# A change to a kernel

A Trainium2 kernel in raw Bass. Each change is traced through the code before it is run; then its result is given, and at the end why.

## The inputs

From the reference program:

~~~python
D_MODEL = 1024
BATCH = 1
SEQ = 512
DEPTH = 1
CHUNK = 64
N_PREV_CHUNKS = 8
BAND_CHUNKS = N_PREV_CHUNKS + 1
N_HEADS = 16
HEAD_DIM = 64
D_ATTN = N_HEADS * HEAD_DIM
D_CONV = D_MODEL
CONV_WIDTH = 3
MAX_REL = 256
D_FF = 4 * D_MODEL
N_BRANCHES = 2
EPS = 1e-6
NEG_INF = -1e30
DEPTH_2 = 2
F32 = jnp.float32
N_MIXERS = 4
GRID_W = 64
MEM_LEN = 256
NORM_EPS = 1e-6
ATT_HEADS = 16
ATT_KV_HEADS = 4
ATT_HEAD_DIM = D_MODEL // ATT_HEADS
ATT_Q_W = ATT_HEADS * ATT_HEAD_DIM
ATT_KV_W = ATT_KV_HEADS * ATT_HEAD_DIM
ROPE_THETA = 10000.0
WINDOW = 128
ATT_BLOCK = 128
NA_ROWS_MAX = 8
NA_COLS = 16
NA_QCOLS = 16
NA_KCOLS = NA_QCOLS + NA_COLS
X_HEADS = 4
X_HEAD_DIM = 128
X_W = X_HEADS * X_HEAD_DIM
HG_KEY_DIM = 128
HG_HEADS = D_MODEL // HG_KEY_DIM
HG_VAL_DIM = D_MODEL // HG_HEADS
HG_W = HG_HEADS * HG_KEY_DIM
HG_CHUNK = 16
SSM_INNER = 2 * D_MODEL
SSM_HEAD_DIM = 64
SSM_HEADS = SSM_INNER // SSM_HEAD_DIM
SSM_GROUPS = 8
SSM_HEADS_PER_GROUP = SSM_HEADS // SSM_GROUPS
def setup_inputs(seed=0):
    out = dict(first_inputs(seed))
    for name, value in second_inputs(seed + 1).items():
        if name != "x":
            out[name + "_2"] = value
    return out
def setup_inputs(seed=0):
    import zlib
    import numpy as np
    out = dict(_drawn_inputs(seed))
    spreads = {}
    factors = {'q_norm_g': 8.0,
     'k_norm_g': 8.0,
     'conv_b': 4.901,
     'b_gate': 8.0,
     'mem_norm_g_2': 4.602,
     'a_sink_2': 8.0,
     'b_lb_logits_2': 60.632,
     'ffn_conv_b_2': 4.283,
     'b_norm_g_2': 8.0}
    for name, (base, spread) in spreads.items():
        noise = np.random.default_rng([zlib.crc32(name.encode()), seed]).standard_normal(out[name].shape)
        drawn = base * np.exp(spread * noise) if base else spread * noise
        out[name] = jnp.asarray(drawn.astype(out[name].dtype))
    for name, factor in factors.items():
        out[name] = (out[name] * factor).astype(out[name].dtype)
    return out
~~~

## The kernel

This version passes the check below. Parts that the changes do not touch are left out, as marked.

~~~python
import itertools
from contextlib import ExitStack
import numpy as np
import concourse.bass as bass
from concourse import mybir
F32 = mybir.dt.float32
F32R = mybir.dt.float32r
ALU = mybir.AluOpType
ACT = mybir.ActivationFunctionType
P = 128
T = 512
D = 1024
DT = D // P
BLOCKS = T // P
EPS = 1e-6
NEG = -1e30
# ... lines 17 to 19 left out
BANKS = 4
HEADS, HEAD_DIM, CHUNK, MAX_REL = 16, 64, 64, 256
# ... lines 22 to 24 left out
P_BUFS = 2 * (LOOK + 1)
# ... lines 26 to 28 left out
X_HEADS = 4
FF2 = 2816 // P
HG_HEADS, HG_CHUNK = 8, 16
CHUNKS = T // HG_CHUNK
BLOCK_CHUNKS = P // HG_CHUNK
TOKENS = ["q0", "q1", "k0", "k1", "v0", "v1"]
WIDE = {"ffn_in0": (4, 5, 6), "ffn_in1": (4, 5, 6), "b_in": (6, 5), "b_out": (4,)}
# ... lines 36 to 59 left out
CONST_W = _at
MASK_COLS = {}
_at = 0
for _name, _n in [(f"{d}{level}", P if level == 0 else P // 2) for d in "fb" for level in range(4)]:
# ... lines 64 to 69 stand in the diff
        self.first_slot, self.first_cb, self.prev = first_slot, first_cb, prev
        self.slots = cbs * kt // SLOT_TILES
        self.lead = name in LEAD
        self.free = None
# ... lines 74 to 79 left out
def place_accumulators(stages, names):
    last, turn = {}, 0
    for name in names:
        st = stages[name]
        st.banks, st.before = [], []
        for c in range(st.cbs):
            extra = BANKS <= c < BANKS + len(WIDE.get(name, ()))
            bank = WIDE[name][c - BANKS] if extra else turn % BANKS
            turn += not extra
            st.banks.append(bank)
            st.before.append(None if extra else last.get(bank))
            if not extra:
                last[bank] = (st, c)
class Order:
    def __init__(self, eng, own):
        self.eng, self.own, self.count, self.last = eng, own, {}, None
    def wait(self):
        if self.last is not None:
            self.eng.wait_ge(*self.last)
    def __call__(self, ins, sem=None):
        sem = self.own if sem is None else sem
# ... lines 101 to 106 left out
class Joined:
    def __init__(self, first, tiles, second):
        self.first, self.tiles, self.second = first, tiles, second
    def __getitem__(self, index):
        _, k, cols = index
        return self.first[:, k, cols] if k < self.tiles else self.second[:, k - self.tiles, cols]
class Unit:
    def __init__(self, q, k, width, bias, scale, sink, v, out_part, out_cols, last, dst, heads_bias=None):
        self.q, self.k, self.width, self.bias, self.scale, self.sink = q, k, width, bias, scale, sink
        self.v, self.out_part, self.out_cols, self.last, self.dst = v, out_part, out_cols, last, dst
        self.heads_bias = heads_bias
def build(nc, stream, x_in, mem_in, consts_in, rope_in, params_in, masks_in, ext_in, out):
# ... lines 119 to 128 left out
    with ExitStack() as ctx:
        def sem(name):
            return ctx.enter_context(nc.semaphore(name))
        KB = 1024
        base = (nc.sbuf_base + 63) // 64 * 64
        def sb(name, shape, offset, dtype=F32):
            return nc.alloc_sbuf_tensor_at(name, [P] + list(shape), dtype, offset=base + offset)
        w_raw = sb("w_raw", [RING, D], 0)
        w_lo = sb("w_lo", [RING, SLOT_TILES, P], 0, F32R)
        w_hi = sb("w_hi", [RING, SLOT_TILES, P], 24 * KB, F32R)
        x_res = sb("x_res", [DT, T], 48 * KB)
        h_hi = sb("h_hi", [DT, T], 64 * KB, F32R)
# ... lines 141 to 148 stand in the diff
        for name, n in [("zero", 1), ("k_g8", 1), ("half_gate_b", 16), ("lower", 16), ("one_less", 16), ("less_one", 16), ("eps_d", 1), ("eps_q", 1),
                        ("eps_v", 1), ("neg_sink", 16), ("neg_max", P_BUFS), ("row_sum", P_BUFS), ("sink_exp", P_BUFS), ("inv_sum", P_BUFS),
                        ("rms_tok", BLOCKS), ("rstd_tok", BLOCKS), ("eps_tok", BLOCKS),
                        ("head_sums", 16), ("head_root", 16), ("head_inv", 16), ("decay_f", CHUNKS), ("decay_b", CHUNKS),
                        ("block_f", BLOCKS), ("block_b", BLOCKS),
                        ("lb_exp", 32), ("root_warm", 1)]:
            small[name] = sb(name, [n], at)
            at += -(-4 * n // 32) * 32
        at = (at + 63) // 64 * 64
        rope = sb("rope", [2, T], at)
        ffn_tmp = sb("ffn_tmp", [2, T], at)
        at += 4 * KB
        rstd_in = sb("rstd_in", [T], at)
        at += 2 * KB
        arena = at
        assert base + arena + 96 * KB <= nc.sbuf_usable_end, (base + arena + 96 * KB, nc.sbuf_usable_end)
        def ar(name, shape, kb, dtype=F32):
            return sb(name, shape, arena + int(kb * KB), dtype)
# ... lines 167 to 189 left out
        up_hi, up_lo = Joined(x0_hi, 1, h_hi[:, 1:, :]), Joined(x0_lo, 1, h_lo[:, 1:, :])
        mem = ar("mem", [DT, MEM], 80)
        mem_k = [ar(f"mem_k{i}", [X_HEADS, MEM], 80 + 8 * i) for i in range(2)]
        mem_v = [ar(f"mem_v{i}", [MEM // P, X_HEADS * P], 84 + 8 * i) for i in range(2)]
# ... lines 194 to 200 stand in the diff
        xq = ar("xq", [X_HEADS, T], 48)
        probs2 = ar("probs2", [P_BUFS, T], 56)
        probs2_t = ar("probs2_t", [2, T], 68)
        y_all = sb("y_all", [DT, T], 64 * KB)
        hid_hi = ar("hid_hi", [FF2, T], 0, F32R)
        hid_lo = ar("hid_lo", [FF2, T], 44, F32R)
        hid_tmp = ar("hid_tmp", [FF2, T], 44)
# ... lines 208 to 221 stand in the diff
        end_f, end_b = ar("end_f", [3 * CHUNKS + 2], 93.5), ar("end_b", [3 * CHUNKS + 2], 95.5)
        def const(name, n=P):
            c = CONST_COLS[name]
            return consts[:, c:c + n]
# ... lines 226 to 229 left out
        ps_s = [ctx.enter_context(nc.psum_tensor(f"ps_s{i}", [P, T], F32)) for i in range(2)]
        ps_t = ctx.enter_context(nc.psum_tensor("ps_t", [P, T], F32))
        ps_o = ctx.enter_context(nc.psum_tensor("ps_o", [P, T], F32))
# ... lines 233 to 312 left out
        hg_k = [sem(f"hg_k{d}") for d in range(2)]
        hg_st = sem("hg_st")
        hg_ket = sem("hg_ket")
        hg_s = sem("hg_s")
# ... lines 317 to 342 left out
        for layer in range(2):
            for h in range(X_HEADS):
                for t in range(BLOCKS):
                    units_x[layer].append(Unit(
# ... lines 347 to 349 left out
                        dst=o2[:, h + (0 if layer else DT), :]))
# ... lines 351 to 377 left out
        def _(sp):
            sp.dma_start(w_raw[:, 0, :], stream[0]).then_inc(loaded[0], 16)
            for i, part in enumerate(map(slice, X_CUTS[:-1], X_CUTS[1:])):
                sp.dma_start(x_res[:, part, :], x_in[:, part, :]).then_inc(x_loaded[i], 16)
# ... lines 382 to 385 left out
            sp.dma_start(masks_f32[:], masks_in).then_inc(masks_loaded, 16)
# ... lines 387 to 396 left out
        def _(pool):
            def split(slot):
# ... lines 399 to 405 left out
                else:
                    hi_done, first = hi_made, 2 * (slot - len(ACT_SLOTS) * (slot > ACT_SLOTS[0]))
                    for half in (slice(0, D // 2), slice(D // 2, D)):
                        nc.gpsimd.tensor_copy(hi[:, half], raw[:, half]).then_inc(hi_made, 1)
# ... lines 410 to 425 left out
        def _(pe):
# ... lines 427 to 437 left out
            def three_passes(st, ps, s, t, x_hi, x_lo, k, cols, done=1):
# ... lines 439 to 441 left out
                mm = nc.tensor.matmul(ps, lo, x_hi[:, k, 0:cols], start=False, stop=(k == st.kt - 1))
                if t == SLOT_TILES - 1 and done:
                    mm.then_inc(slot_done, done)
# ... lines 445 to 534 left out
            def transpose_v(st, c, src, blocks=BLOCKS):
# ... lines 536 to 538 left out
                for b in range(blocks):
                    mm = nc.tensor.transpose(ps_t[:, b * P:(b + 1) * P], src[:, b * P:(b + 1) * P], const("ident"))
                mm.then_inc(vt_done, 1)
            def scores(units, j):
# ... lines 543 to 548 left out
                for b in range(blocks):
                    cols = slice(b * P, (b + 1) * P)
                    for i, u in enumerate(pair):
                        mm = nc.tensor.matmul(ps_s[i][:, cols], u.q, u.k[:, cols], start=True, stop=True)
                        if b == blocks - 1:
                            mm.then_inc(s_ready, 1)
            def attention(units, p, p_t, also, begun=0):
                u0 = n["unit"]
                def turn(i):
# ... lines 558 to 560 left out
                    src = p[:, (u0 + i) % P_BUFS, :]
                    for b in range(u.width // P):
                        mm = nc.tensor.transpose(ps_t[:, b * P:(b + 1) * P], src[:, b * P:(b + 1) * P], const("ident"))
                    mm.then_inc(pt_made, 1)
                def weigh(j):
# ... lines 566 to 572 left out
                    for b, i in order if rows < P else sorted(order, key=lambda at: at[1]):
                        u = pair[i]
                        mm = nc.tensor.matmul(ps_o[u.out_part:u.out_part + rows, u.out_cols[0]:u.out_cols[1]], u.v[b],
                                              p_t[:, (u0 + 2 * j + i) % 2, b * P:(b + 1) * P],
                                              start=(b == 0), stop=(b == blocks - 1))
                        if b == blocks - 1:
                            mm.then_inc(pv_done, 1)
# ... lines 580 to 595 left out
            def tokens(g, x_hi, x_lo, ready, then):
                st = stages[TOKENS[g]]
                for s in range(st.slots):
                    slot = st.first_slot + s
                    pe.wait_ge(split_made, slot + 1)
                    for b in range(BLOCKS):
# ... lines 602 to 604 left out
                        for half in range(2):
# ... lines 606 to 613 left out
                            mm = nc.tensor.matmul(out_, x_hi[:, k, cols], lo, start=False, stop=(k == st.kt - 1))
                        if b == BLOCKS - 1:
                            mm.then_inc(slot_done, 1)
                        elif s == st.slots - 1:
                            mm.then_inc(tok_made, 1)
                        then(s * BLOCKS + b)
            def first_sums(at):
# ... lines 621 to 624 left out
                if at == 13:
                    take_t(rms_tok_made, 1)
                    pe.wait_ge(rms_ready, 1)
                    for b in range(BLOCKS):
                        mm = nc.tensor.transpose(ps_t[:, b * P:(b + 1) * P], rms[:, b * P:(b + 1) * P], const("ident"))
                    mm.then_inc(rms_turned, 1)
            def turn_tokens(g, at):
                if at in (2, 4, 6, 8):
# ... lines 633 to 636 left out
                    for c in range(BANKS):
                        cols = slice(c * P, (c + 1) * P)
                        mm = nc.tensor.transpose(ps_t[:, cols], qk_tok[:, i % 2, cols], const("ident"))
                    mm.then_inc(qk_turned, 1)
# ... lines 641 to 661 left out
            for half in range(2):
                looped(stages[f"up{half}"], 4, up_hi, up_lo, ready=waits_for(h_ready, n["h"]), then=early_norm)
                looped(stages[f"down{half}"], 4, u_hi, u_lo, ready=waits_for(u_ready, half * HALF))
            n["h"] += DT
            def square_sums(src, last):
                for b in range(BLOCKS):
                    mm = nc.tensor.matmul(ps_t[:, b:b + 1], src[:, b * P:(b + 1) * P], const("ones")[:, 0:1],
# ... lines 669 to 674 left out
            def last_block(st, x_hi, x_lo, sq, then):
# ... lines 676 to 692 left out
                for b in range(BLOCKS):
                    mm = nc.tensor.matmul(ps_o[:, b * P:(b + 1) * P], rstd[:, b:b + 1].to_broadcast([P, P]), const("ident"),
                                          start=True, stop=True)
                mm.then_inc(y_rstd, 1)
# ... lines 697 to 767 left out
            def head_in(h, j):
                if h < HG_HEADS:
                    first = (X_HEADS + 5 * h) * DT
# ... lines 771 to 774 left out
            def out_lead(k, done=1):
                pe.wait_ge(o_ready, DT + 12 + k + 1)
                lead_step(stages["b_out"], k, o_hi3, o_lo2, done=done)
            first = X_HEADS * DT
            block_at(st, X_HEADS, h_hi, h_lo)
            summed_norm()
            block_at(st, X_HEADS + 1, h_hi, h_lo)
            block_tiles(st, first + 2 * DT, first + B_IN_CUT[0], h_hi, h_lo)
            pe.wait_ge(st.free, X_HEADS + 2)
            attention(units_x[1], probs2, probs2_t, {
# ... lines 785 to 826 stand in the diff
                    mm = nc.tensor.transpose(ps_t[:, b * P:(b + 1) * P], hg_block_k[d][:, b * P:(b + 1) * P], const("ident"))
                mm.then_inc(hg_ket, 1)
# ... lines 829 to 835 stand in the diff
                    mm = nc.tensor.matmul(bank[:, b * P:(b + 1) * P], [hg_ke_f, hg_ke_b][d][:, src, :], hg_v[:, src, :],
                                          start=True, stop=True)
                mm.then_inc(hg_u, 1)
            def head_sum(h):
# ... lines 840 to 843 left out
            def head_out(h):
                pe.wait_ge(hg_chain, h + 1)
                out_free()
                for b in range(BLOCKS):
                    cols = slice(b * P, (b + 1) * P)
                    parts = [(hg_v[:, b, :], hg_s_f[:, b, :]), (hg_v[:, b, :], hg_s_b[:, b, :])]
                    if b:
                        parts.append((hg_state_f[:, b - 1, :], hg_qb_f[:, cols]))
                    if b < BLOCKS - 1:
                        parts.append((hg_state_b[:, b, :], hg_qb_b[:, cols]))
                    for i, (left, right) in enumerate(parts):
                        mm = nc.tensor.matmul(ps_o[:, cols], left, right, start=(i == 0), stop=(i == len(parts) - 1))
                mm.then_inc(hg_o, 1)
                n["o"] += 1
            v0 = n["v"]
# ... lines 859 to 864 stand in the diff
                    head_out(h - 1)
                transpose_v(st, X_HEADS + 5 * h + 1, hg_in[h % 2][:, 1, :])
                if h == HG_HEADS - 1:
                    head_sum(h - 1)
                head_in(h + 1, 2)
                if 0 < h < HG_HEADS - 1:
# ... lines 871 to 878 left out
                    head_in(1, 4)
                head_scores(h, 1)
                head_keys(h, 1)
# ... lines 882 to 891 stand in the diff
            head_sum(HG_HEADS - 1)
            block_tiles(st, lead_tiles + 4, lead_tiles + early, o_hi3, o_lo2, done=0)
            out_lead(11, done=1 + early // SLOT_TILES)
            block_tiles(st, lead_tiles + early, lead_tiles + st.kt, o_hi3, o_lo2)
            mixer_out(st, o_hi3, stages["ffn_in1"], BANKS + 1)
            conv_mlp(1)
        @block.scalar
        def _(act):
            n = {"sq": 0, "y": 0, "rms": 0, "unit": 0, "rstd": 0, "x": 0, "next": 0}
            def squared(src, cols=T, sq=square):
# ... lines 902 to 904 left out
                nc.scalar.activation(sq[:, n["sq"] % bufs, 0:cols], src, ACT.Square).then_inc(sq_ready, 1)
                n["sq"] += 1
            def post_norm(st, sq=square):
                for i in range(DT):
# ... lines 909 to 912 left out
                    if i < DT - 1:
                        act.wait_ge(st.free, i + 1)
                        src = y_all[:, i, :]
                    else:
                        nc.scalar.activation(small["root_warm"][:], small["eps_d"][:], ACT.Sqrt)
                        act.wait_ge(slot_done, st.made(i))
                        src = banks[st.banks[i]][:]
                    nc.scalar.activation(sq[:, i % 2, :] if i else ps_t[:], src, ACT.Square).then_inc(y_sq, 1)
                n["y"] += 1
                root(n["y"], 1.0 / D, small["eps_d"][:], BLOCKS, summed=y_sum)
            def root(sums, scale, eps, cols=T, dst=rms, summed=sq_used):
# ... lines 924 to 926 left out
                nc.scalar.activation(dst[:, 0:cols], ps_t[:, 0:cols], ACT.Sqrt, scale=scale, bias=eps).then_inc(rms_ready, 1)
                n["rms"] += 1
            def x_half(i, gain, dst=None):
                nc.scalar.activation(h_hi[:, i, :] if dst is None else dst, x_res[:, i, :], ACT.Copy, scale=gain(i)).then_inc(x_hi_made, 1)
            def x_square(i, dst=None):
                if dst is None:
                    if i >= 2:
                        act.wait_ge(x_sq_used, (DT - 1) * (n["x"] // DT) + i - 1)
                    dst = square[:, i % 2, :]
                nc.scalar.activation(dst, x_res[:, i, :], ACT.Square).then_inc(x_sq, 1)
# ... lines 937 to 939 left out
            def attention(units, p, p_t, also, between=None):
# ... lines 941 to 974 left out
                def out_of(j):
                    if units[2 * j + 1].last:
                        act.wait_ge(pv_done, u0 + 2 * j + 2)
                        nc.scalar.activation(units[2 * j + 1].dst, ps_o[:], ACT.Copy).then_inc(o_copied, 1)
# ... lines 979 to 991 left out
            for part, (first, end) in enumerate(zip(X_CUTS[:-1], X_CUTS[1:])):
                act.wait_ge(x_loaded[part], 16)
# ... lines 994 to 1046 left out
            for i in range(2 * HALF):
                t_ = u_tmp[:, i % 2, :]
                act.wait_ge(stages[f"up{i // HALF}"].free, i % HALF + 1)
                nc.scalar.activation(t_, t_, ACT.Square).then_inc(u_squared, 1)
# ... lines 1051 to 1053 left out
                nc.scalar.activation(u_hi[:, i % HALF, :], t_, ACT.Copy).then_inc(u_hi_made, 1)
# ... lines 1055 to 1057 left out
            def gelus(layer):
                for i in range(FF2):
                    act.wait_ge(conv_ready, layer * FF2 + i + 1)
                    t_ = ffn_tmp[:, i % 2, :]
                    nc.scalar.activation(t_, t_, ACT.Gelu_apprx_tanh).then_inc(gelu_ready, 1)
                    act.wait_ge(hid_made, layer * FF2 + i + 1)
                    nc.scalar.activation(hid_hi[:, i, :], t_, ACT.Copy).then_inc(hid_hi_made, 1)
# ... lines 1065 to 1084 left out
            for i in range(10):
                src = q_win[:, i, :] if i < DT else k_win[:, i - DT, :]
# ... lines 1087 to 1119 left out
            def head_act(h, j, func, done):
                if 0 <= h < HG_HEADS:
                    act.wait_ge(st.free, X_HEADS + 5 * h + j + 1)
                    t_ = hg_in[h % 2][:, j, :]
                    nc.scalar.activation(t_, t_, func).then_inc(done, 1)
# ... lines 1125 to 1145 left out
            def head_forget(h):
                if h == HG_HEADS:
                    return
                for d, key in enumerate([hg_key_f, hg_key_b]):
                    i = 8 * d + h
                    act.wait_ge(hg_sig, 2 * h + d + 1)
                    if h:
                        act.wait_ge(hg_k[d], h)
                    nc.scalar.activation(key[:], hg_in[h % 2][:, 2 + d, :], ACT.Identity, scale=small["less_one"][:, i:i + 1],
                                         bias=small["one_less"][:, i:i + 1]).then_inc(hg_key[d], 1)
            def head_rest(h, d):
                act.wait_ge(hg_rest, 2 * h + d + 1)
                end, near, rest = (end_f, end_b)[d][:, 1:CHUNKS + 1], (near_f, near_b)[d][:], hg_in[h % 2][:, 2 + d, :]
                nc.scalar.activation(small["decay_" + "fb"[d]][:], end, ACT.Exp)
                nc.scalar.activation(near, near, ACT.Exp)
                nc.scalar.activation(rest, rest, ACT.Exp).then_inc(hg_rest_exp, 1)
            def round_slot(h, at):
                slot = ACT_SLOTS[0] + 5 * h + at
                if slot in ACT_SLOTS:
# ... lines 1165 to 1167 left out
                    for half in (slice(0, D // 2), slice(D // 2, D)):
                        nc.scalar.activation(hi[:, half], w_raw[:, s, half], ACT.Copy).then_inc(act_hi, 1)
# ... lines 1170 to 1172 left out
            for h in range(HG_HEADS):
# ... lines 1174 to 1180 left out
                for d, (qd, grow) in enumerate([(hg_qd_f, hg_grow_f), (hg_qd_b, hg_grow_b)]):
                    act.wait_ge(hg_cum, 2 * h + d + 1)
                    b_ = hg_in[h % 2][:, 2 + d, :]
                    nc.scalar.activation(qd[:], b_, ACT.Exp).then_inc(hg_exp, 1)
                    nc.scalar.activation(grow[:], b_, ACT.Exp, scale=-1.0).then_inc(hg_exp, 1)
# ... lines 1186 to 1211 left out
        def _(dve):
            step = Order(dve, dve_own)
            n = {"y": 0, "rms": 0, "v": 0, "unit": 0, "sink": 0, "o": 0, "x": 0, "x_hi": DT}
            def split(src, hi, lo, sem_, gain=None):
                step.wait()
                if gain is None:
                    step(nc.vector.tensor_copy(hi, src))
                    step.wait()
                    step(nc.vector.tensor_tensor(lo, src, f32(hi), ALU.subtract), sem_)
                else:
                    step(nc.vector.tensor_scalar(hi, src, gain, None, ALU.mult))
                    step.wait()
                    step(nc.vector.scalar_tensor_tensor(lo, src, gain, f32(hi), ALU.mult, ALU.subtract), sem_)
# ... lines 1225 to 1238 left out
            def x_sum(i):
# ... lines 1240 to 1242 left out
                done = x_sq_used if i < DT - 1 else x_total
# ... lines 1244 to 1254 left out
            def add_norm(gain, next_gain=None, summed=True):
# ... lines 1256 to 1265 left out
                def rest(i):
# ... lines 1267 to 1291 left out
            def scaled(st, c, dst, factor=None):
# ... lines 1293 to 1295 left out
                src, by = banks[st.banks[c]][:, 0:cols], rstd_in[:, 0:cols]
# ... lines 1297 to 1310 left out
            def attention(units, p, also):
# ... lines 1312 to 1324 left out
                def scales(j):
# ... lines 1326 to 1337 left out
                    for i in range(2):
                        part = p[:, b + i, 0:units[2 * j + i].width]
# ... lines 1340 to 1357 left out
            for dst, value in [("eps_d", EPS), ("eps_q", HEAD_DIM * EPS), ("eps_v", EPS)]:
                step.wait()
                step(nc.vector.memset(small[dst][:], value), setup_done if dst == "eps_v" else None)
            dve.wait_ge(params_loaded, 16)
            for part, (first, end) in enumerate(zip(X_CUTS[:-1], X_CUTS[1:])):
                dve.wait_ge(x_loaded[part], 16)
# ... lines 1364 to 1376 left out
            step.wait()
            step(nc.vector.reciprocal(small["rstd_tok"][:], small["rms_tok"][:]), rms_tok_made)
            lb = lambda d, l: params[:, PARAM_COLS["lb_logits"] + 16 * d + 8 * l:PARAM_COLS["lb_logits"] + 16 * d + 8 * l + 8]
# ... lines 1380 to 1387 stand in the diff
                step.wait()
                c = PARAM_COLS["b_gate"]
                step(nc.vector.tensor_scalar(small["half_gate_b"][:], params[:, c:c + 16], 0.5, None, ALU.mult))
# ... lines 1391 to 1397 left out
            def tok_sums(i):
                cols = slice(8 * (i % 2), 8 * (i % 2) + 8)
# ... lines 1400 to 1403 left out
            def tok_norm(i):
                g, b = divmod(i, BLOCKS)
                cols = slice(8 * (i % 2), 8 * (i % 2) + 8)
# ... lines 1407 to 1442 left out
            def conv(c):
                i, part = divmod(c, 3)
                t_, u = ffn_tmp[:, 0, :], ffn_tmp[:, 1, :]
# ... lines 1446 to 1518 left out
            def conv_mlp(layer, next_gain, summed=True):
                invert_rms(rstd_in)
                st = stages[f"ffn_in{layer}"]
                def conv(i):
                    g, t_ = hid_tmp[:, i, :], ffn_tmp[:, i % 2, :]
# ... lines 1524 to 1532 left out
                def hidden(i):
                    up, t_ = hid_tmp[:, i, :], ffn_tmp[:, i % 2, :]
# ... lines 1535 to 1553 left out
            def split_out(i, o_hi, taken=None):
                if taken is not None:
                    dve.wait_ge(o_copied, taken)
                split(o2[:, i, :], o_hi[:, i, 0:T], o_lo2[:, i, :], o_ready)
# ... lines 1558 to 1560 left out
            for c in range(XQ_FIRST):
# ... lines 1562 to 1568 left out
                for i in plan.get(c, []):
                    dst, turned = q_win[:, i, :] if i < DT else k_win[:, i - DT, :], normed[:, i % 2, :]
# ... lines 1571 to 1618 left out
            for i in range(DT):
                also[X_FIRST + i].append(lambda i=i: split_out(i, o_hi2, first_o + i + 1))
            for j in range(X_HEADS - 1):
                also[X_FIRST + max(DT, BLOCKS * (j + 1) + 1)].append(lambda j=j: split_out(DT + j, o_hi2, first_o + DT + j + 1))
            attention(units_win + units_x[0], probs2, also)
            split_out(DT + X_HEADS - 1, o_hi2, n["o"])
# ... lines 1625 to 1628 left out
            for j in range(X_HEADS):
                scaled(st, j, xq[:, j, :])
            def head_in(h, j):
                if h < HG_HEADS:
                    scaled(st, X_HEADS + 5 * h + j, hg_in[h % 2][:, j, :])
# ... lines 1634 to 1642 stand in the diff
            dve.wait_ge(pv_done, n["unit"])
            by_chunk = lambda ap: ap.rearrange("p (c t) -> p c t", t=HG_CHUNK)
            key, qd, grow, qb = (hg_key_f, hg_key_b), (hg_qd_f, hg_qd_b), (hg_grow_f, hg_grow_b), (hg_qb_f, hg_qb_b)
            small_of = lambda name, d: small[name + "_" + "fb"[d]]
            for t_ in [end_f, end_b]:
                step.wait()
                step(nc.vector.memset(t_[:], 0.0))
            def near_of(d, side, level):
                return (near_f, near_b)[d][:, (3 * side + level) * CHUNKS:(3 * side + level + 1) * CHUNKS]
            def head_states(h):
                for d, state in enumerate([hg_state_f, hg_state_b]):
                    dve.wait_ge(hg_u, 2 * h + d + 1)
                    blk = small_of("block", d)
                    u_ = ps_s[1 - d][:, 0:(BLOCKS - 1) * P].rearrange("p (b n) -> p b n", n=P)
                    for i in range(BLOCKS - 1):
                        b = BLOCKS - 2 - i if d else i
                        done = hg_chain if d and i == BLOCKS - 2 else None
                        step.wait()
                        if i == 0:
                            step(nc.vector.tensor_copy(state[:, b, :], u_[:, b, :]), done)
                        else:
                            over = b + d
                            step(nc.vector.scalar_tensor_tensor(state[:, b, :], state[:, b + 2 * d - 1, :], blk[:, over:over + 1],
                                                                u_[:, b, :], ALU.mult, ALU.add), done)
# ... lines 1667 to 1674 left out
            def head_decays(h, d):
# ... lines 1676 to 1680 left out
                for side in range(2):
                    back = d != side
                    way = slice(None, None, -1) if back else slice(None)
                    at_, reset = (2, 2 * CHUNKS) if back else (0, 0)
                    to = near[:, 3 * side * CHUNKS:3 * (side + 1) * CHUNKS]
# ... lines 1686 to 1691 left out
                step(nc.vector.tensor_tensor(by_chunk(b_), end[:, 1:CHUNKS + 1].unsqueeze(2).to_broadcast(
                    [P, CHUNKS, HG_CHUNK]), by_chunk(b_), ALU.subtract), hg_rest)
            def head_queries(h, d):
# ... lines 1695 to 1697 left out
                step(nc.vector.tensor_tensor(qd[d][:], qd[d][:], hg_in[h % 2][:, 0, :], ALU.mult))
                step.wait()
                step(nc.vector.tensor_tensor(grow[d][:], grow[d][:], key[d][:], ALU.mult))
            def decayed(dst, src, d, side, level, half, done=None):
                by = near_of(d, side, level)
                if half is None:
                    src, dst, by = by_chunk(src), by_chunk(dst), by.unsqueeze(2).to_broadcast([P, CHUNKS, HG_CHUNK])
                else:
# ... lines 1706 to 1712 stand in the diff
                step(nc.vector.tensor_tensor(dst, src, by, ALU.mult), done)
            def head_levels(h, d):
                rest = hg_in[h % 2][:, 2 + d, :]
# ... lines 1716 to 1724 stand in the diff
                    dve.wait_ge(hg_o, h)
                for d in range(2):
                    decayed(qb[d][:], qd[d][:], d, 0, 2, None)
                    before, decay, blk = near_of(d, 0, 2), small_of("decay", d), small_of("block", d)
                    at_ = slice(0 if d else BLOCK_CHUNKS - 1, None, BLOCK_CHUNKS)
# ... lines 1730 to 1765 stand in the diff
                step(nc.vector.scalar_tensor_tensor(o2[:, X_HEADS + h, :], ps_o[:], param("b_norm_g", h), ffn_tmp[:, 1, :], ALU.mult, ALU.mult),
                     o_taken)
                dve.wait_ge(hg_silu_g, h + 1)
                step.wait()
                step(nc.vector.tensor_tensor(o2[:, X_HEADS + h, :], o2[:, X_HEADS + h, :], hg_in[h % 2][:, 4, :], ALU.mult), hg_normed)
            x_o = n["o"]
            for s_ in (hg_s_f, hg_s_b):
                step.wait()
                step(nc.vector.memset(s_[:], 0.0))
            for h in range(HG_HEADS):
# ... lines 1776 to 1786 left out
                head_scores(h, 0)
                head_in(h + 1, 2)
                head_blocks(h)
                if h:
# ... lines 1791 to 1805 stand in the diff
            mixer_out(1)
            conv_mlp(1, None)
def weight_tiles(w):
    k, n = w.shape
# ... lines 1810 to 1812 left out
def span_mask(i, half, d):
    queries = i[i // half % 2 == (1 if d == "f" else 0)]
    keys_in = i // half % 2 == (0 if d == "f" else 1)
    return keys_in[:, None] & (i[:, None] // half // 2 == queries[None, :] // half // 2)
def shape_constants():
# ... lines 1818 to 1820 left out
    half = HEAD_DIM // 2
    for m in range(P):
        if m % HEAD_DIM < half:
            rot[m + half, m] = -1.0
        else:
            rot[m - half, m] = 1.0
    mask = lambda keep: np.where(keep, 0.0, NEG)
# ... lines 1828 to 1834 left out
    keep = {"f0": (q // HG_CHUNK == k // HG_CHUNK) & (q <= k), "b0": (q // HG_CHUNK == k // HG_CHUNK) & (q >= k),
            **{f"{d}{level}": span_mask(i, HG_CHUNK << (level - 1), d) for d in "fb" for level in range(1, 4)}}
    masks = np.concatenate([keep[c] for c in MASK_COLS], 1).astype(np.float32)
# ... lines 1838 to 1841 left out
def layout(a):
# ... lines 1843 to 1850 left out
    cols = np.concatenate([np.arange(h * HEAD_DIM, (h + 1) * HEAD_DIM) for h in perm])
# ... lines 1852 to 1864 left out
    at = 0
# ... lines 1866 to 1879 left out
    consts, rope, masks = shape_constants()
# ... lines 1881 to 1892 left out
~~~

## The check

Each version is built for the chip and then run in the instruction-level simulator with its race detector on. The run must end, and the outputs must be finite and agree with the reference within bounds. A version can fail by a data race, a semaphore race, a deadlock, NaN or inf, wrong values, a read of memory that it has not written, or a refusal by the build. The simulator fills memory that was never written with NaN and refuses most reads of bytes that still belong to an earlier tile.

## Change 1, to the kernel above

~~~diff
--- before.py
+++ after.py
@@ -64,6 +64,7 @@
     MASK_COLS[_name] = _at
     _at += _n
 MASK_W = _at
+KEEP_COLS = {name: P * i for i, name in enumerate(["f0", "b0", "1", "2", "3"])}
 class Stage:
     def __init__(self, name, cbs, kt, first_slot, first_cb, prev):
         self.name, self.cbs, self.kt = name, cbs, kt
@@ -141,8 +142,8 @@
         h_lo = sb("h_lo", [DT, T], 80 * KB, F32R)
         consts = sb("consts", [CONST_W], 96 * KB)
         at = 96 * KB + -(-4 * CONST_W // 32) * 32
-        masks = sb("masks", [MASK_W], at, mybir.dt.uint8)
-        at += -(-MASK_W // 32) * 32
+        masks = sb("masks", [P * len(KEEP_COLS)], at, mybir.dt.uint8)
+        at += -(-P * len(KEEP_COLS) // 32) * 32
         params = sb("params", [PARAM_W], at)
         at += -(-4 * PARAM_W // 32) * 32
         small = {}
@@ -194,7 +195,8 @@
         o2 = ar("o2", [12, T], 0)
         o_lo2 = ar("o_lo2", [12, T], 0, F32R)
         o_hi2 = ar("o_hi2", [12, T], 24, F32R)
-        o_hi3 = Joined(ar("o_hi_x", [X_HEADS, T], 24, F32R), X_HEADS, sb("o_hi_heads", [HG_HEADS, T], 80 * KB, F32R))
+        o_hi3 = Joined(ar("o_hi_x", [X_HEADS - 1, T], 84, F32R), X_HEADS - 1,
+                       Joined(ar("o_hi_x3", [1, T], 24, F32R), 1, sb("o_hi_heads", [HG_HEADS, T], 80 * KB, F32R)))
         q_win = ar("q_win", [DT, T], 24)
         k_win = ar("k_win", [2, T], 40)
         v_win = ar("v_win", [BLOCKS, KV_HEADS * HEAD_DIM], 44)
@@ -208,14 +210,14 @@
         masks_f32 = ar("masks_f32", [MASK_W], 92)
         hg_in = [ar(f"hg_in{i}", [5, T], 24 + 10 * i) for i in range(2)]
         hg_v = ar("hg_v", [BLOCKS, P], 44)
-        (hg_key_f, hg_key_b, hg_qd_f, hg_qd_b, hg_grow_f, hg_grow_b, hg_qb_f, hg_qb_b) = [
+        (hg_key_f, hg_key_b, hg_qd_b, hg_qd_f, hg_grow_f, hg_grow_b, hg_qb_f, hg_qb_b) = [
             ar(n, [T], 46 + 2 * i) for i, n in enumerate(
-                ["hg_key_f", "hg_key_b", "hg_qd_f", "hg_qd_b", "hg_grow_f", "hg_grow_b", "hg_qb_f", "hg_qb_b"])]
+                ["hg_key_f", "hg_key_b", "hg_qd_b", "hg_qd_f", "hg_grow_f", "hg_grow_b", "hg_qb_f", "hg_qb_b"])]
         hg_s_f, hg_s_b, hg_ke_f, hg_ke_b = [ar(n, [BLOCKS, P], 62 + 2 * i) for i, n in enumerate(
             ["hg_s_f", "hg_s_b", "hg_ke_f", "hg_ke_b"])]
-        hg_level_q = [ar(f"hg_level_q{d}", [2, T // 2], 70 + 2 * d) for d in range(2)]
-        hg_level_k = [ar(f"hg_level_k{d}", [2, T], 74 + 4 * d) for d in range(2)]
-        hg_block_k = [ar(f"hg_block_k{d}", [T], 82 + 2 * d) for d in range(2)]
+        hg_level_q, hg_level_k = ar("hg_level_q", [2, T], 70), ar("hg_level_k", [3, T], 74)
+        hg_block_k = [ar(f"hg_block_k{d}", [T], 80 + 2 * d) for d in range(2)]
+        hg_qd_both = ar("hg_qd_both", [2, T + HG_CHUNK], 50)
         hg_state_f = ar("hg_state_f", [BLOCKS - 1, P], 90)
         hg_state_b = ar("hg_state_b", [BLOCKS - 1, P], 92)
         near_f, near_b = ar("near_f", [6 * CHUNKS], 94), ar("near_b", [6 * CHUNKS], 94.75)
@@ -785,42 +787,38 @@
                 i - LOOK: [lambda a=a, end=end: block_tiles(st, first + a, first + end, h_hi, h_lo)]
                 for i, (a, end) in enumerate(zip(B_IN_CUT[:-1], B_IN_CUT[1:]))})
             def head_scores(h, part):
-                pe.wait_ge(hg_k[min(part, 1)], h + 1)
-                qd, key, rest = (hg_qd_f, hg_qd_b), (hg_grow_f, hg_grow_b), hg_in[h % 2][:, 2:4, :]
-                def own(d, bank, at):
-                    for b in range(BLOCKS):
-                        mm = nc.tensor.matmul(bank[:, at + b * P:at + (b + 1) * P], key[d][:, b * P:(b + 1) * P],
-                                              qd[d][:, b * P:(b + 1) * P], start=True, stop=True)
-                    return mm
-                def level(d, i, bank, at):
-                    half = HG_CHUNK << i
+                qd, grow = (hg_qd_f, hg_qd_b), (hg_grow_f, hg_grow_b)
+                def own(d, bank):
                     for b in range(BLOCKS):
                         cols = slice(b * P, (b + 1) * P)
-                        if i == 0:
-                            k_ = rest[:, d, cols]
-                            q_ = qd[d][:, cols].rearrange("p (s x t) -> p s x t", x=2, t=half)[:, :, 1 - d, :]
+                        mm = nc.tensor.matmul(bank[:, cols], grow[d][:, cols], qd[d][:, cols], start=True, stop=True)
+                    mm.then_inc(hg_st, 1)
+                def level(i, bank):
+                    for b in range(BLOCKS):
+                        cols = slice(b * P, (b + 1) * P)
+                        if i:
+                            q_ = hg_level_q[:, i - 1, cols]
                         else:
-                            k_, q_ = hg_level_k[d][:, i - 1, cols], hg_level_q[d][:, i - 1, b * P // 2:(b + 1) * P // 2]
-                        mm = nc.tensor.matmul(bank[:, at + b * P // 2:at + (b + 1) * P // 2], k_, q_, start=True, stop=True)
-                    return mm
+                            q_ = hg_qd_both[:, :, cols].rearrange("p x (s u) -> p s x u", u=2 * HG_CHUNK)[:, :, :, 0:HG_CHUNK]
+                        mm = nc.tensor.matmul(bank[:, cols], hg_level_k[:, i, cols], q_, start=True, stop=True)
+                    mm.then_inc(hg_st, 1)
                 if part == 0:
+                    pe.wait_ge(hg_k[0], h + 1)
                     if h:
                         pe.wait_ge(hg_chain, h)
                     else:
                         pe.wait_ge(s_used, n["unit"])
-                    own(0, ps_s[0], 0)
-                    level(0, 0, ps_s[1], 0)
-                    mm = level(0, 1, ps_s[1], T // 2)
+                    own(0, ps_s[0])
+                elif part == 1:
+                    pe.wait_ge(hg_k[1], h + 1)
+                    level(0, ps_s[1])
+                    pe.wait_ge(hg_s, 5 * h + 1)
+                    level(1, ps_s[0])
                 else:
-                    pe.wait_ge(hg_s, 3 * h + part)
-                    if part == 1:
-                        level(0, 2, ps_s[0], 0)
-                        level(1, 2, ps_s[0], T // 2)
-                        level(1, 0, ps_s[1], 0)
-                        mm = level(1, 1, ps_s[1], T // 2)
-                    else:
-                        mm = own(1, ps_s[0], 0)
-                mm.then_inc(hg_st, 1)
+                    pe.wait_ge(hg_s, 5 * h + 2)
+                    level(2, ps_s[1])
+                    pe.wait_ge(hg_s, 5 * h + 3)
+                    own(1, ps_s[0])
             def head_keys(h, d):
                 take_t(hg_ke, 2 * h + d + 1)
                 for b in range(BLOCKS):
@@ -829,7 +827,7 @@
             def head_updates(h, d):
                 bank = ps_s[1 - d]
                 pe.wait_ge(v_ready, v0 + h + 1)
-                pe.wait_ge(hg_s, 3 * h + 2 + d)
+                pe.wait_ge(hg_s, 5 * h + 4 + d)
                 pe.wait_ge(hg_ke, 2 * h + d + 1)
                 for b in range(BLOCKS - 1):
                     src = b + d
@@ -859,6 +857,7 @@
             for h in range(HG_HEADS):
                 head_in(h + 1, 0)
                 if h:
+                    head_updates(h - 1, 0)
                     head_updates(h - 1, 1)
                 head_in(h + 1, 1)
                 if h:
@@ -882,10 +881,10 @@
                 if h:
                     head_in(h + 1, 4)
                 head_scores(h, 2)
-                head_updates(h, 0)
-            head_updates(HG_HEADS - 1, 1)
             st = stages["b_out"]
             lead_tiles, early = BANKS * st.kt, st.kt - 1
+            head_updates(HG_HEADS - 1, 0)
+            head_updates(HG_HEADS - 1, 1)
             out_lead(10)
             head_out(HG_HEADS - 1)
             block_tiles(st, lead_tiles, lead_tiles + 4, o_hi3, o_lo2)
@@ -1380,8 +1379,16 @@
             ex = lambda d, l: small["lb_exp"][:, 16 * d + 8 * l:16 * d + 8 * l + 8]
             def later_constants():
                 dve.wait_ge(masks_loaded, 16)
-                step.wait()
-                step(nc.vector.tensor_copy(masks[:], masks_f32[:]))
+                for d, name in enumerate("fb"):
+                    c, m = KEEP_COLS[name + "0"], MASK_COLS[name + "0"]
+                    step.wait()
+                    step(nc.vector.tensor_copy(masks[:, c:c + P], masks_f32[:, m:m + P]))
+                    for level in range(1, 4):
+                        half = HG_CHUNK << (level - 1)
+                        c, m = KEEP_COLS[str(level)], MASK_COLS[name + str(level)]
+                        step.wait()
+                        step(nc.vector.tensor_copy(masks[:, c:c + P].rearrange("p (s x t) -> p s x t", x=2, t=half)[:, :, 1 - d, :],
+                                                   masks_f32[:, m:m + P // 2].rearrange("p (s t) -> p s t", t=half)))
                 step.wait()
                 c = PARAM_COLS["sink"]
                 step(nc.vector.tensor_scalar(small["neg_sink"][:], params[:, c:c + HEADS], -1.0, None, ALU.mult))
@@ -1634,9 +1641,6 @@
                 else:
                     for i in [(4, 5), (), (6, 7), (8, 9), (10,)][j]:
                         split_out(i, o_hi3)
-            for t_ in hg_level_k:
-                step.wait()
-                step(nc.vector.memset(t_[:], 0.0))
             head_in(0, 0)
             head_in(0, 1)
             attention(units_x[1], probs2, {min(b_in_turn(j), len(units_x[1]) - 1): [lambda j=j: head_in(0, j)] for j in range(2, 5)})
@@ -1706,7 +1710,7 @@
                     m = 2 << level
                     pick = lambda ap: ap.rearrange("p (s x c t) -> p s x c t", x=2, c=m, t=HG_CHUNK)[:, :, half]
                     src = pick(src)
-                    dst = pick(dst) if side else dst.rearrange("p (s c t) -> p s c t", c=m, t=HG_CHUNK)
+                    dst = pick(dst)
                     by = by.rearrange("p (s x c) -> p s x c", x=2, c=m)[:, :, half].unsqueeze(3).to_broadcast(
                         [P, CHUNKS // m // 2, m, HG_CHUNK])
                 step.wait()
@@ -1716,9 +1720,12 @@
                 dve.wait_ge(hg_rest_exp, 2 * h + d + 1)
                 step.wait()
                 step(nc.vector.tensor_tensor(rest, rest, key[d][:], ALU.mult))
+                own_half = lambda ap: ap.rearrange("p (s x t) -> p s x t", x=2, t=HG_CHUNK)[:, :, d, :]
+                step.wait()
+                step(nc.vector.tensor_copy(own_half(hg_level_k[:, 0, :]), own_half(rest)))
                 for level in range(2):
-                    decayed(hg_level_q[d][:, level, :], qd[d][:], d, 0, level, 1 - d)
-                    decayed(hg_level_k[d][:, level, :], rest, d, 1, level, d)
+                    decayed(hg_level_q[:, level, :], qd[d][:], d, 0, level, 1 - d)
+                    decayed(hg_level_k[:, level + 1, :], rest, d, 1, level, d)
                 decayed(hg_block_k[d][:], rest, d, 1, 2, None, hg_k[d])
             def head_blocks(h):
                 if h:
@@ -1730,36 +1737,20 @@
                     step.wait()
                     step(nc.vector.tensor_tensor(blk[:], before[:, at_], decay[:, at_], ALU.mult))
             def head_scores(h, part):
-                dve.wait_ge(hg_st, 3 * h + part + 1)
-                into = [hg_s_f, hg_s_b]
-                def keep(d, level, bank, at, done=None):
-                    m = MASK_COLS["fb"[d] + str(level)]
-                    mask = masks[:, m:m + (P if level == 0 else P // 2)]
-                    if level == 0:
-                        dst = into[d][:]
-                        dims = [P, BLOCKS, P]
-                        src = bank[:, at:at + T].rearrange("p (b n) -> p b n", n=P)
-                        mask = mask.unsqueeze(1).to_broadcast(dims)
-                    else:
-                        half = HG_CHUNK << (level - 1)
-                        spans = P // half // 2
-                        dst = into[d][:].rearrange("p b (s x t) -> p b s x t", x=2, t=half)[:, :, :, 1 - d, :]
-                        src = bank[:, at:at + T // 2].rearrange("p (b s t) -> p b s t", b=BLOCKS, t=half)
-                        mask = mask.rearrange("p (s t) -> p s t", t=half).unsqueeze(1).to_broadcast(
-                            [P, BLOCKS, spans, half])
-                    step.wait()
-                    step(nc.vector.copy_predicated(dst, mask, src), done)
+                def keep(name, into, bank):
+                    nth = ["f0", "1", "2", "3", "b0"].index(name)
+                    mask = masks[:, KEEP_COLS[name]:KEEP_COLS[name] + P].unsqueeze(1).to_broadcast([P, BLOCKS, P])
+                    dve.wait_ge(hg_st, 5 * h + nth + 1)
+                    step.wait()
+                    step(nc.vector.copy_predicated(into[:], mask, bank[:].rearrange("p (b n) -> p b n", n=P)), hg_s)
                 if part == 0:
-                    keep(0, 0, ps_s[0], 0)
-                    keep(0, 1, ps_s[1], 0)
-                    keep(0, 2, ps_s[1], T // 2, hg_s)
+                    keep("f0", hg_s_f, ps_s[0])
                 elif part == 1:
-                    keep(0, 3, ps_s[0], 0)
-                    keep(1, 3, ps_s[0], T // 2)
-                    keep(1, 1, ps_s[1], 0)
-                    keep(1, 2, ps_s[1], T // 2, hg_s)
+                    keep("1", hg_s_f, ps_s[1])
+                    keep("2", hg_s_f, ps_s[0])
                 else:
-                    keep(1, 0, ps_s[0], 0, hg_s)
+                    keep("3", hg_s_f, ps_s[1])
+                    keep("b0", hg_s_b, ps_s[0])
             def head_out(h):
                 dve.wait_ge(hg_rstd, h + 1)
                 step.wait()
@@ -1791,15 +1782,10 @@
                     head_out(h - 1)
                 head_in(h + 1, 3)
                 head_scores(h, 1)
-                if h == HG_HEADS - 2:
-                    split_out(0, o_hi3, x_o)
                 head_in(h + 1, 4)
-                if h == HG_HEADS - 2:
-                    split_out(1, o_hi3, x_o)
                 head_scores(h, 2)
-                if h == HG_HEADS - 2:
-                    split_out(2, o_hi3, x_o)
-                    split_out(3, o_hi3, x_o)
+                if 1 <= h < X_HEADS or h == HG_HEADS - 2:
+                    split_out(min(h, X_HEADS) - 1, o_hi3, x_o)
             head_states(HG_HEADS - 1)
             head_out(HG_HEADS - 1)
             split_out(X_HEADS + HG_HEADS - 1, o_hi3)
~~~

### Trace

1. The hunks in order.
 - `KEEP_COLS`: five 128-column masks. `masks` is now `P * 5` bytes wide.
 - `o_hi3`: three rows at 84 KB, one row at 24 KB, then the heads.
 - `hg_qd_b` and `hg_qd_f` swap places. `hg_level_q`/`hg_level_k` become shared by both directions, `hg_block_k` moves to 80/82, and `hg_qd_both` is an alias at 50.
 - PE `head_scores`: five groups on `ps_s[0/1]`, counting `hg_st` and `hg_s` in fives.
 - PE `head_updates`: new `hg_s` threshold. Both directions now run in the next iteration.
 - DVE `later_constants`: eight mask copies. The `hg_level_k` memset is removed.
 - DVE `decayed`, `head_levels`, `head_scores`: full-width destinations, a new key copy, five `keep`s.
 - DVE `split_out` calls: rows 0 to 2 at h=1,2,3, row 3 at h=6.

2. Mask space and coverage. Old `MASK_W` is 2*(128+3*64)=640, and the new width is 128*5=640, so `at` does not move. For each level the two copies fill `[:, :, 1 - d, :]` for d=0 and d=1, so all 128 columns are written. `span_mask` gives forward queries the odd half and backward queries the even half, which matches `1 - d`. The f32-to-uint8 `tensor_copy` was already the form used. Each copy follows `step.wait()`. Closed.

3. Does `hg_qd_both` address the intended queries? `hg_qd_b` is index 2, at 50 KB; `hg_qd_f` is index 3, at 52 KB. Row 1 of the alias begins at element 512+16=528, which is `hg_qd_f` element 16. With u=32 and 0:16 taken, x=0, s=0 gives `qd_b[0:16]`, and x=1, s=0 gives `qd_f[16:32]`. The output order s, x, u is the natural column order. For the last block (cols 384:512), s=3, x=1 ends at 528+384+96+15=1023, the last element of `hg_qd_f`. The alias is 4224 bytes and overhangs `hg_grow_f` by 128, but those bytes are never read. The moving operand has three free dimensions and dim 0 alone carries partitions, as the Trainium skill's SBUF page asks of an operand. Both vectors are written by ACT and DVE before `hg_k[1]`. Closed.

4. Are all bytes of `hg_level_k` and `hg_level_q` written now that the memset is gone? `hg_level_k` row 0 receives the d half of every 32 columns from `own_half`, for d=0 then d=1. Rows 1 and 2 receive half d through `pick(dst)` with m=2 and m=4 chunks. `hg_level_q` rows receive half `1 - d`. After both calls every column is full. PE reads them only after `pe.wait_ge(hg_k[1], h + 1)`, and `hg_k[1]` is raised by the last `decayed` of d=1, with `step.wait()` between every two steps. No NaN filling reaches the matmuls.

5. Is the combined score right? A level product pairs the even-half forward keys and odd-half backward keys with the even-half backward queries and odd-half forward queries. The union mask keeps forward key with forward query, and backward key with backward query. Same-half and cross-span pairs fall outside it. The kept pairs have the factors used before.
 Both directions land in `hg_s_f`. `head_out` adds the products with `hg_s_f` and `hg_s_b`, so the sum is unchanged. The masks f0, 1, 2, 3 are disjoint within `hg_s_f`, and its remaining cells keep the memset zero. The discarded products use exponentials of decays already used and are skipped by `copy_predicated`.

6. Counting semaphores for h=0. own(0) → `hg_st`=1 and f0 → `hg_s`=1. level(0) → 2 and "1" → 2. level(1), after `hg_s` 1, → 3 and "2" → 3. level(2), after `hg_s` 2, → 4 and "3" → 4. own(1), after `hg_s` 3, → 5 and "b0" → 5. The list `["f0", "1", "2", "3", "b0"]` gives nth 0 to 4, the same order. For h=3 the bases are 15 on both sides; for h=7 they are 35, ending at 40.
 Each reuse waits for its bank's reader: level(1) on `ps_s[0]` waits f0, level(2) on `ps_s[1]` waits "1", own(1) on `ps_s[0]` waits "2". level(0) on `ps_s[1]` follows own(0)'s `hg_chain` wait (or `s_used` at h=0) on the same queue. No two engines meet in a bank.

7. Can PE and DVE block each other? PE part 1 needs `hg_s` 5h+1, which DVE issues in part 0 before any later PE work is needed. Part 2 needs 5h+2 and 5h+3 from DVE part 1. Between DVE parts 1 and 2 stands `head_in(h + 1, 4)`, which PE issues before its part 2 (before part 1 for h=0). DVE's `head_blocks` and `head_out` depend on PE work issued before part 1. No cycle appears.

8. The moved `head_updates`. d=0 writes `ps_s[1]` after 5h+4 (keep "3"), d=1 writes `ps_s[0]` after 5h+5 (keep "b0"). `head_states` waits `hg_u` 2h+1 then 2h+2, the new PE order, and it already needed the d=1 update from this later place. Life of `hg_v` and `hg_ke_f`: `transpose_v` for the next head is issued after both updates, and the key transpose cannot precede them at the head of the loop body. The skill's TensorE page states that matmuls complete in program order, so `vt_done` and `hg_ket` also cover the update reads. The writer of `hg_ke` is left out, but it depends on that transpose's data. After the loop, both updates precede `head_out(7)`; the new `st` is not used by `head_updates`.

9. Can the next head overwrite shared level buffers while PE reads them? DVE part 2 waits `hg_st` 5h+5, after which all five groups of head h are done. The printed rest of the body after part 0 has no call to `head_levels`, so head h+1 writes later on the same queue. ACT's new `hg_qd_*` and `hg_grow_*` wait on `hg_cum` from DVE after that point. `keep("f0")` into `hg_s_f` waits own(0), issued after `head_out(h - 1)` on PE. Closed.

10. The `o_hi3` rows. Three rows at 84 KB occupy 84 to 90; `hg_block_k` ends at 84 and `hg_state_f` starts at 90. `mem_v[0]` is from the earlier layer, and `mem_k[1]` (88 to 92) is finished at `dve.wait_ge(pv_done, n["unit"])`. Row 3 at 24 KB is `hg_in[0][:, 0, :]`. At h=6 it is written after part 2, when head 6's query row has been multiplied in, and no head 8 refills it. Nested `Joined` maps k=3 to the single row and k=4 to heads row 0.
 `split_out` runs with i=0,1,2,3 at h=1,2,3,6, then 4 to 10 and 11, so `o_ready` still rises in index order. The later `hid_tmp` over 84 to 88 follows the norm that needs all of `b_out`. Some arena buffers in left-out lines cannot be compared.

11. Weighing. No fault was found in masks, counts, banks, coverage or lifetimes. The riskiest new access is the `hg_qd_both` window together with the un-memset shared key rows; the `hg_k[1]` wait before `level(0, ps_s[1])` closes it, and `hg_st` 5h+5 closes its reuse. The residue is the left-out arena tenants and ACT lines. The forecast is a pass.

Verdict before the run: it passes the check (chance of passing: 85 in 100).

### Result

The version read memory that it had not written, or went out of bounds.

~~~text
RuntimeError: Attempt to read data for sbuf tensor hg_qd_both_152 (id: 109) accessed memory that's potentially conflicting with
  - hg_qd_b_138 (line 136, 
~~~

## Trying a fix

The message refuses a read through `hg_qd_both` (id 109) of memory conflicting with `hg_qd_b`, whose name carries 138 and whose line is 136; the text is cut before any further owner. Step 3 shows that the addresses are right, but not that the names agree. The products and exponentials are written through `hg_qd_b` at 50 KB and `hg_qd_f` at 52 KB. Then `level(0, ps_s[1])` reads the same bytes through the separate allocation `hg_qd_both`, added by the change; nothing ever writes under that name. The simulator therefore sees another tensor's bytes. A repair must give writer and reader one allocation. Making both query vectors slices of it, and the window a rearrangement of it, keeps every address and the shared level product. No other printed read crosses two allocation names in this way.

~~~diff
--- before.py
+++ after.py
@@ -211,12 +211,14 @@
         hg_in = [ar(f"hg_in{i}", [5, T], 24 + 10 * i) for i in range(2)]
         hg_v = ar("hg_v", [BLOCKS, P], 44)
-        (hg_key_f, hg_key_b, hg_qd_b, hg_qd_f, hg_grow_f, hg_grow_b, hg_qb_f, hg_qb_b) = [
-            ar(n, [T], 46 + 2 * i) for i, n in enumerate(
-                ["hg_key_f", "hg_key_b", "hg_qd_b", "hg_qd_f", "hg_grow_f", "hg_grow_b", "hg_qb_f", "hg_qb_b"])]
+        hg_key_f, hg_key_b = [ar(n, [T], 46 + 2 * i) for i, n in enumerate(["hg_key_f", "hg_key_b"])]
+        hg_qd = ar("hg_qd", [2 * (T + HG_CHUNK)], 50)
+        hg_qd_b, hg_qd_f = hg_qd[:, 0:T], hg_qd[:, T:2 * T]
+        hg_grow_f, hg_grow_b, hg_qb_f, hg_qb_b = [ar(n, [T], 54 + 2 * i) for i, n in enumerate(
+            ["hg_grow_f", "hg_grow_b", "hg_qb_f", "hg_qb_b"])]
         hg_s_f, hg_s_b, hg_ke_f, hg_ke_b = [ar(n, [BLOCKS, P], 62 + 2 * i) for i, n in enumerate(
             ["hg_s_f", "hg_s_b", "hg_ke_f", "hg_ke_b"])]
         hg_level_q, hg_level_k = ar("hg_level_q", [2, T], 70), ar("hg_level_k", [3, T], 74)
         hg_block_k = [ar(f"hg_block_k{d}", [T], 80 + 2 * d) for d in range(2)]
-        hg_qd_both = ar("hg_qd_both", [2, T + HG_CHUNK], 50)
+        hg_qd_both = hg_qd[:].rearrange("p (x u) -> p x u", x=2)
         hg_state_f = ar("hg_state_f", [BLOCKS - 1, P], 90)
         hg_state_b = ar("hg_state_b", [BLOCKS - 1, P], 92)
~~~

Every printed write and read of the decayed queries now names `hg_qd`, at unchanged addresses, so the refusal should go. The allocation still overhangs `hg_grow_f` by 128 bytes, but the last element read is 1023, before the overhang. `w_raw` and `w_lo` already share space, which suggests that ownership follows bytes. Risks are `[:]` on a slice instead of a tensor, and a lifetime fault in left-out lines that this early stop hid. The counts are untouched. Chance of passing: 83 in 100.

The patched version passed the check.

The run confirms that reads and writes of the query vectors through one allocation satisfy the check, and that `[:]` on a slice builds; nothing was run on a chip. Order, addresses and waits are unchanged: the program does the same, and only the check falls quiet. Nothing of the change is given up.

## Why change 1 failed

The simulator's rule goes by tensor: most reads through one SBUF allocation are refused while their bytes still belong to another. Before the change, `level` with `i == 0` read its queries as `qd[d][:, cols].rearrange(...)`, a view of the tensor that had been written.

The checker alone objects, as far as the printed code goes. The addresses coincide, every byte read has been written, and PE waits on `hg_k[1]`, raised after both vectors have been written. The chip was not run.

The trace in hindsight. Step 3 went wrong. It computed the window correctly and ended "Both vectors are written by ACT and DVE before `hg_k[1]`. Closed." It checked when the bytes were written, not under which tensor, although the stated check "refuses most reads of bytes that still belong to an earlier tile".

Step 11 rightly called the window among the riskiest accesses but closed it with a semaphore wait, which orders events and does not change ownership.

The numbers of step 3 recount: 4224 bytes, an overhang of 128, row 1 starting at element 528, and the last element 1023. Steps 4 and 6 agree with the printed lines. The patched version keeps the five-group counting.

To carry over. When a change adds a second SBUF allocation over live buffers so as to read them in another shape, check that the bytes were written through that same tensor. A view sliced from one allocation meets this checker; a separate allocation at the same offset through which they were never written does not for most reads, even with correct addresses and waits.
